# A change to a kernel

A Trainium2 kernel in Tile. Each change is traced through the code before it is run; then its result is given, and at the end why.

## The reference

~~~python
import jax, jax.numpy as jnp
from jax import lax
import numpy as np
D_MODEL = 2048
BATCH = 1
SEQ = 256
DEPTH = 1
N_SUB = 3
D_FF = 5632
POOL_WINDOWS = (2, 4, 8, 16)
POOL_GROUPS = len(POOL_WINDOWS)
POOL_GROUP_W = D_MODEL // 8
POOL_W = POOL_GROUPS * POOL_GROUP_W
HEAD_DIM = 64
N_HEADS = 16
N_KV_HEADS = 2
GQA_GROUP = N_HEADS // N_KV_HEADS
WINDOW = 128
BLK = 128
NUM_BUCKETS = 32
MAX_EXACT = NUM_BUCKETS // 2
REL_MAX_DIST = 128
EPS = 1e-6
NEG_INF = -1e30
IN_SPLITS = (POOL_W, N_HEADS * HEAD_DIM, N_KV_HEADS * HEAD_DIM, N_KV_HEADS * HEAD_DIM, D_MODEL, D_MODEL)
IN_W = sum(IN_SPLITS)
kernel_name = "hybrid_pool_swa_gated_macaron_block"
def rms_norm(x, g):
    xf = x.astype(jnp.float32)
    y = xf * lax.rsqrt(jnp.mean(xf * xf, axis=-1, keepdims=True) + EPS)
    return (y * g.astype(jnp.float32)).astype(x.dtype)
def modulate(h, shift, scale):
    return h * (1 + scale) + shift
def swiglu(h, w_gu, w_down):
    g, u = jnp.split(h @ w_gu, 2, axis=-1)
    return (jax.nn.silu(g) * u) @ w_down
def multiscale_pool(u, pool_mix, pool_scale):
    B, S, _ = u.shape
    uf = u.astype(jnp.float32).reshape(B, S, POOL_GROUPS, POOL_GROUP_W)
    cs = jnp.pad(jnp.cumsum(uf, axis=1), ((0, 0), (1, 0), (0, 0), (0, 0)))
    t1 = np.arange(1, S + 1)
    outs = []
    for gi, w in enumerate(POOL_WINDOWS):
        lo = np.maximum(t1 - w, 0)
        cnt = np.minimum(t1, w).astype(np.float32)[None, :, None]
        win_sum = cs[:, 1:, gi] - cs[:, lo, gi]
        outs.append(win_sum / cnt - uf[:, :, gi])
    pooled = jnp.stack(outs, axis=2).astype(u.dtype)
    mixed = jnp.einsum('bsgc,gcd->bsgd', pooled, pool_mix)
    return mixed.reshape(B, S, POOL_W) * pool_scale
def rel_bucket_band():
    ql = np.arange(BLK)[:, None]
    j = np.arange(2 * BLK)[None, :]
    n = np.clip(BLK + ql - j, 0, None)
    nf = np.maximum(n, 1).astype(np.float32)
    large = MAX_EXACT + (np.log(nf / MAX_EXACT) / np.log(REL_MAX_DIST / MAX_EXACT)
                         * (NUM_BUCKETS - MAX_EXACT)).astype(np.int32)
    large = np.minimum(large, NUM_BUCKETS - 1)
    return np.where(n < MAX_EXACT, n, large).astype(np.int32)
def band_mask(nb):
    qpos = (np.arange(nb)[:, None, None] * BLK + np.arange(BLK)[None, :, None])
    kpos = ((np.arange(nb)[:, None, None] - 1) * BLK + np.arange(2 * BLK)[None, None, :])
    dist = qpos - kpos
    return (dist >= 0) & (dist < WINDOW) & (kpos >= 0)
def swa_sink_attention(q, k, v, q_gain, k_gain, sinks, rel_bias):
    B, S = q.shape[:2]
    nb = S // BLK
    q = rms_norm(q, q_gain)
    k = rms_norm(k, k_gain)
    qb = q.reshape(B, nb, BLK, N_KV_HEADS, GQA_GROUP, HEAD_DIM)
    def band(t):
        tb = t.reshape(B, nb, BLK, N_KV_HEADS, HEAD_DIM)
        prev = jnp.pad(tb, ((0, 0), (1, 0), (0, 0), (0, 0), (0, 0)))[:, :nb]
        return jnp.concatenate([prev, tb], axis=2)
    kband, vband = band(k), band(v)
    logits = jnp.einsum('bnqkgd,bnjkd->bnkgqj', qb, kband).astype(jnp.float32) * (HEAD_DIM ** -0.5)
    bias = rel_bias.astype(jnp.float32)[rel_bucket_band()]
    bias = jnp.transpose(bias, (2, 0, 1)).reshape(N_KV_HEADS, GQA_GROUP, BLK, 2 * BLK)
    logits = logits + bias
    mask = band_mask(nb)[None, :, None, None]
    logits = jnp.where(mask, logits, NEG_INF)
    sink = jnp.broadcast_to(sinks.astype(jnp.float32).reshape(1, 1, N_KV_HEADS, GQA_GROUP, 1, 1),
                            logits.shape[:-1] + (1,))
    p = jax.nn.softmax(jnp.concatenate([logits, sink], axis=-1), axis=-1)[..., :-1]
    out = jnp.einsum('bnkgqj,bnjkd->bnqkgd', p.astype(v.dtype), vband)
    return out.reshape(B, S, N_HEADS * HEAD_DIM)
def setup_inputs(seed: int = 0) -> dict:
    key = jax.random.key(seed)
    ks = jax.random.split(key, 24)
    L = DEPTH
    def dense(k, shape, fan_in):
        return jax.random.normal(k, shape, jnp.float32) * (fan_in ** -0.5)
    def gain(k, shape, s=0.05):
        return 1.0 + s * jax.random.normal(k, shape, jnp.float32)
    return {
        "x": jax.random.normal(ks[0], (BATCH, SEQ, D_MODEL), jnp.float32),
        "c": jax.random.normal(ks[1], (BATCH, D_MODEL), jnp.float32),
        "w_ada": dense(ks[2], (L, D_MODEL, 3 * N_SUB * D_MODEL), D_MODEL),
        "b_ada": 0.02 * jax.random.normal(ks[3], (L, 3 * N_SUB * D_MODEL), jnp.float32),
        "g_ffn1": gain(ks[4], (L, D_MODEL)),
        "w_ffn1_gu": dense(ks[5], (L, D_MODEL, 2 * D_FF), D_MODEL),
        "w_ffn1_down": dense(ks[6], (L, D_FF, D_MODEL), D_FF),
        "g_mix": gain(ks[7], (L, D_MODEL)),
        "w_in": dense(ks[8], (L, D_MODEL, IN_W), D_MODEL),
        "pool_mix": dense(ks[9], (L, POOL_GROUPS, POOL_GROUP_W, POOL_GROUP_W), POOL_GROUP_W),
        "pool_scale": gain(ks[10], (L, POOL_W), 0.1),
        "w_pool_up": dense(ks[11], (L, POOL_W, D_MODEL), POOL_W),
        "q_gain": gain(ks[12], (L, HEAD_DIM)),
        "k_gain": gain(ks[13], (L, HEAD_DIM)),
        "sinks": jax.random.normal(ks[14], (L, N_HEADS), jnp.float32),
        "rel_bias": 0.5 * jax.random.normal(ks[15], (NUM_BUCKETS, N_HEADS), jnp.float32),
        "w_attn_up": dense(ks[16], (L, N_HEADS * HEAD_DIM, D_MODEL), N_HEADS * HEAD_DIM),
        "w_o": dense(ks[17], (L, D_MODEL, D_MODEL), D_MODEL),
        "g_ffn2": gain(ks[18], (L, D_MODEL)),
        "w_ffn2_gu": dense(ks[19], (L, D_MODEL, 2 * D_FF), D_MODEL),
        "w_ffn2_down": dense(ks[20], (L, D_FF, D_MODEL), D_FF),
    }
def reference(x, c, w_ada, b_ada, g_ffn1, w_ffn1_gu, w_ffn1_down, g_mix, w_in, pool_mix,
              pool_scale, w_pool_up, q_gain, k_gain, sinks, rel_bias, w_attn_up, w_o,
              g_ffn2, w_ffn2_gu, w_ffn2_down):
    B, S, D = x.shape
    split_idx = [int(s) for s in np.cumsum(IN_SPLITS)[:-1]]
    for l in range(DEPTH):
        mod = (jax.nn.silu(c) @ w_ada[l] + b_ada[l]).reshape(B, 3 * N_SUB, 1, D)
        h = modulate(rms_norm(x, g_ffn1[l]), mod[:, 0], mod[:, 1])
        x = x + 0.5 * mod[:, 2] * swiglu(h, w_ffn1_gu[l], w_ffn1_down[l])
        h = modulate(rms_norm(x, g_mix[l]), mod[:, 3], mod[:, 4])
        z = h @ w_in[l]
        u_pool, q, k, v, ga, gb = jnp.split(z, split_idx, axis=-1)
        y_pool = multiscale_pool(u_pool, pool_mix[l], pool_scale[l]) @ w_pool_up[l]
        y_attn = swa_sink_attention(
            q.reshape(B, S, N_HEADS, HEAD_DIM),
            k.reshape(B, S, N_KV_HEADS, HEAD_DIM),
            v.reshape(B, S, N_KV_HEADS, HEAD_DIM),
            q_gain[l], k_gain[l], sinks[l], rel_bias) @ w_attn_up[l]
        merged = jax.nn.sigmoid(ga) * y_pool + jax.nn.sigmoid(gb) * y_attn
        x = x + mod[:, 5] * (merged @ w_o[l])
        h = modulate(rms_norm(x, g_ffn2[l]), mod[:, 6], mod[:, 7])
        x = x + 0.5 * mod[:, 8] * swiglu(h, w_ffn2_gu[l], w_ffn2_down[l])
    return x
_drawn_inputs = setup_inputs
def setup_inputs(seed=0):
    import zlib
    import numpy as np
    out = dict(_drawn_inputs(seed))
    spreads = {}
    factors = {'g_ffn1': 2.735,
     'g_mix': 3.112,
     'q_gain': 8.0,
     'k_gain': 8.0,
     'sinks': 21.376,
     'g_ffn2': 3.079}
    for name, (base, spread) in spreads.items():
        noise = np.random.default_rng([zlib.crc32(name.encode()), seed]).standard_normal(out[name].shape)
        drawn = base * np.exp(spread * noise) if base else spread * noise
        out[name] = __import__('jax').numpy.asarray(drawn.astype(out[name].dtype))
    for name, factor in factors.items():
        out[name] = (out[name] * factor).astype(out[name].dtype)
    return out
~~~

## The kernel

This version passes the check below. Parts that the changes do not touch are left out, as marked.

~~~python
from collections import deque
from contextlib import ExitStack
import concourse.bass as bass
import concourse.tile as tile
from concourse import mybir
from concourse._compat import with_exitstack
from concourse.masks import make_identity
F32 = mybir.dt.float32
F32R = mybir.dt.float32r
BF16 = mybir.dt.bfloat16
AF = mybir.ActivationFunctionType
ALU = mybir.AluOpType
AX = mybir.AxisListType
P = 128
D = 2048
S = 256
T = S // P
DFF = 5632
KD = D // P
KF = DFF // P
NH, NKV, HD = 16, 2, 64
POOL_WINDOWS = (2, 4, 8, 16)
PW = 1024
GW = 256
EPS = 1e-6
NEG = -1e30
CW = 512
SW = 1024
NB = 32
TOE = 384
RAW = 6
T2 = 3
TAIL = 4
TA, TB = 5, 4
NS = 7
LAG = 2
ROOM = 2.6
@with_exitstack
def trunk_layer(ctx, tc, x, c, w_ada, b_ada, g_ffn1, w_ffn1_gu, w_ffn1_down, g_mix, w_in,
                pool_mix, pool_scale, w_pool_up, q_gain, k_gain, sinks, rel_bias, w_attn_up,
                w_o, g_ffn2, w_ffn2_gu, w_ffn2_down, pool_w, onehot, out):
    nc = tc.nc
    pool = lambda name, bufs=1, **kw: ctx.enter_context(tc.tile_pool(name=name, bufs=bufs, **kw))
    const = pool("const")
    sb = pool("sb")
    ps = pool("ps", space=bass.MemoryType.PSUM)
    dram = pool("dram", space=bass.MemoryType.DRAM)
    uid = [0]
    def nm(s):
        uid[0] += 1
        return f"{s}_{uid[0]}"
    def t_(shape, tag, bufs=1, dt=F32):
        return sb.tile(list(shape), dt, tag=tag, bufs=bufs, name=nm(tag))
    cur, rr, held = [0], [0], set()
    def bank_at(i, shape):
        return ps.tile(list(shape), F32, tag=f"bank{i}", name=nm("bank"))
    def bank(shape=(P, CW)):
        for _ in range(4):
            rr[0] = (rr[0] + 1) % 4
            i = (1 - cur[0]) * 4 + rr[0]
            if i not in held:
                return bank_at(i, shape)
        raise RuntimeError("no bank free in the written order")
    ident = const.tile([P, P], F32, name="ident")
    make_identity(nc, ident)
    ones_f = const.tile([P, P], F32, name="ones_f")
    nc.gpsimd.memset(ones_f, 1.0)
    ones = const.tile([P, P], F32R, name="ones")
    nc.vector.tensor_copy(ones, ones_f)
    x_sb = const.tile([P, T, D], F32, name="x_sb")
    KG, KB = 3 * KD + PW // P, 6 * KD
    gcol = const.tile([P, KG], F32, name="gcol")
    bcol = const.tile([P, KB], F32, name="bcol")
    psc = gcol[:, 3 * KD:]
    cs = const.tile([P, KD], F32, name="cs")
    ctx.enter_context(tc.manual_schedule())
    late, plan, pushed, done = deque(), {}, [0], [0]
    def turn_():
        for f in late.popleft():
            f()
        for f in plan.pop(done[0], ()):
            f()
        done[0] += 1
    def push(f):
        late.append([f])
        pushed[0] += 1
        while len(late) > LAG:
            turn_()
    def drain():
        while late:
            turn_()
    def at(n, f, first=False):
        fs = plan.setdefault(max(n, done[0]), [])
        fs.insert(0, f) if first else fs.append(f)
    ends = set()
    def hop(n, f, g):
        while n in ends:
            n += 1
        at(n, f)
        at(n + 1, g)
    def flush():
        drain()
        for n in sorted(plan):
            for f in plan.pop(n):
                f()
    busy, room = {}, {}
    def spread(n, m, cost):
        out, left = [], 0.0
        while len(out) < m:
            left = min(left, 2 * cost) + max(0.0, room.get(n, ROOM) - busy.get(n, 0.0))
            while left >= cost and len(out) < m:
                out.append(n)
                left -= cost
            n += 1
        return out
    def will(n, t):
        busy[n] = busy.get(n, 0.0) + t
    ada_v = w_ada[0].rearrange("(k p) n -> p k n", p=P)
    mcol = const.tile([P, 9, KD], F32, name="mcol")
    gates = {}
    def mod_col(j, b, c0):
        k, n = c0 // P, b.shape[1] // P
        d = t_([P, n, P], "t2", T2)
        nc.vector.tensor_tensor(d, b.rearrange("p (a q) -> p a q", a=n),
                                ident.unsqueeze(1).to_broadcast([P, n, P]), ALU.mult)
        m = mcol[:, j, k:k + n]
        nc.vector.tensor_reduce(m, d, AX.X, ALU.add)
        i, o = j // 3, j % 3
        bc = bcol[:, (2 * i + o) * KD + k:(2 * i + o) * KD + k + n]
        if o == 0:
            nc.vector.tensor_tensor(m, m, bc, ALU.add)
        else:
            nc.vector.scalar_tensor_tensor(out=m, in0=m, scalar=1.0, in1=bc, op0=ALU.add, op1=ALU.add)
            nc.vector.tensor_tensor(m, m, gcol[:, i * KD + k:i * KD + k + n], ALU.mult)
    def ada_plan(js, n0):
        def sums(j, c0, a, n, o):
            got = []
            def halves():
                hi, lo = t_([P, CW], "t2", T2, F32R), t_([P, CW], "t2", T2, F32R)
                nc.scalar.copy(hi, a[0][:, o:o + CW])
                nc.vector.tensor_tensor(lo, a[0][:, o:o + CW], hi.bitcast(F32), ALU.subtract)
                got.extend((hi, lo))
            def prod():
                got.append(bank())
                nc.tensor.matmul(got[2], ones, got[0], start=True, stop=False)
                nc.tensor.matmul(got[2], ones, got[1], start=False, stop=True)
            def use():
                if j % 3 == 2:
                    if j not in gates:
                        gates[j] = t_([P, D], "gate", 1)
                    nc.scalar.activation(gates[j][:, c0 + o:c0 + o + CW], got[2], AF.Copy, scale=1.0 if j == 5 else 0.5)
                else:
                    mod_col(j, got[2], c0 + o)
            at(n, halves)
            hop(n + 2, prod, use)
        for j, c0, a_w in js:
            a, r, nk = [], [], 2 * SW // a_w
            where = spread(n0, KD, 1.28 * a_w / SW)
            for kk, n in enumerate(where):
                def go(j=j, c0=c0, kk=kk, a=a, r=r, w=a_w, nk=nk):
                    if kk == 0:
                        a.append(t_([P, w], "acc", 2))
                        if j % 3 == 2:
                            nc.gpsimd.memset(a[0], 0.0)
                            nc.gpsimd.dma_start(a[0][0:1, :], b_ada[0:1, j * D + c0:j * D + c0 + w])
                    if kk % nk == 0:
                        r[:] = [t_([P, nk, w], "raw", RAW)]
                        nc.sync.dma_start(r[0], ada_v[:, kk:kk + nk, j * D + c0:j * D + c0 + w])
                    sc = cs[:, kk:kk + 1]
                    if kk == 0 and j % 3 != 2:
                        nc.vector.tensor_scalar_mul(a[0], r[0][:, 0, :], sc)
                    else:
                        nc.vector.scalar_tensor_tensor(out=a[0], in0=r[0][:, kk % nk, :], scalar=sc, in1=a[0],
                                                       op0=ALU.mult, op1=ALU.add)
                at(n, go)
                will(n, 1.28 * a_w / SW)
            n0 = n
            for i in range(a_w // CW):
                sums(j, c0, a, n + 1 + 2 * i, i * CW)
    class Set:
        def __init__(self, w, nk, cols, stat, flip=True, late=False):
            self.w, self.nk, self.stat = w, nk, stat
            c0, cw = self.cols = cols
            self.chunks = [(o, min(CW, cw - o)) for o in range(0, cw, CW)]
            self.flip, self.late, self.banks = flip, late, None
            if not late:
                self.take()
        def take(self):
            if self.flip:
                cur[0] = 1 - cur[0]
            if self.late:
                held.update(range(cur[0] * 4, cur[0] * 4 + 4))
                self.group = cur[0]
            self.banks = [[bank_at(cur[0] * 4 + 2 * t + i, (P, w)) for i, (_, w) in enumerate(self.chunks)]
                          for t in range(T)]
        def load(self, k0, n):
            c0, cw = self.cols
            raw = t_([P, n, cw], "raw", RAW)
            nc.sync.dma_start(raw, self.w[k0 * P:(k0 + n) * P, c0:c0 + cw].rearrange("(k p) n -> p k n", p=P))
            return raw
        def hi_half(self, raw_k):
            wh = t_([P, self.cols[1]], "wh", 3, F32R)
            nc.scalar.copy(wh, raw_k)
            return wh
        def slot(self, where):
            cw = self.cols[1]
            if where == "w":
                return t_([P, cw], "wh", 3, F32R), t_([P, cw], "wl", 3, F32R)
            if isinstance(where, str):
                where = t_([P, 2, cw], where, RAW if where == "raw" else 1, F32R)
            return where[:, 0, :], where[:, 1, :]
        def prep(self, k, raw_k, extra=False, fine=False, given=None):
            c0, cw = self.cols
            if given is not None:
                wh, wl = given, t_([P, cw], "wl", 3, F32R)
            else:
                wh, wl = self.slot("sg" if extra else "w")
            if given is None:
                nc.scalar.copy(wh, raw_k)
            step = CW if fine else cw
# ... lines 221 to 224 left out
        def mm(self, item, t, chunks=None, k0=0, k1=None, order=range(3)):
# ... lines 226 to 231 left out
            ch = [(i, slice(*self.chunks[i])) for i in range(len(self.chunks))]
            ch = [(i, slice(o.start, o.start + o.stop)) for i, o in ch if chunks is None or i in chunks]
            for q in order:
                a, w = terms[q]
                for i, o in ch:
                    nc.tensor.matmul(self.banks[t][i], a[:, sl], w[:, o], start=first and q == 0, stop=last and q == 2)
        def free(self, t, i):
            held.discard(self.group * 4 + 2 * t + i)
            return self.banks[t][i]
        def pushes(self, ka, kb, k0=0, k1=None, between=None):
            grp = min(2 * SW // self.cols[1], 4)
            for a in range(ka, kb, grp):
                raw = self.load(a, min(grp, kb - a))
                for k in range(a, min(a + grp, kb)):
                    item = self.prep(k, raw[:, k - a, :])
                    if between is not None and k == ka:
                        between()
                    push(lambda item=item: [self.mm(item, t, None, k0, k1) for t in range(T)])
    ssq = const.tile([P, T, 5], F32, name="ssq")
    nc.gpsimd.memset(ssq, 2 * EPS)
    st = const.tile([P, 8, T], F32, name="st")
    def sumsq(t, n):
        junk = t_([P, CW], "junk", 1, BF16)
        nc.scalar.activation(junk, x_sb[:, t, n * CW:(n + 1) * CW], AF.Square, scale=(D / 2) ** -0.5,
                             accum_out=ssq[:, t, n:n + 1])
    def rsqrt2(v2, s0, r0, a):
        nc.scalar.activation(s0, v2, AF.Sqrt, scale=0.5)
        nc.vector.reciprocal(r0, s0)
        if v2.shape[1] == 1:
            nc.vector.scalar_tensor_tensor(out=a, in0=v2, scalar=r0, in1=r0, op0=ALU.mult, op1=ALU.mult)
        else:
            nc.vector.tensor_tensor(a, r0, r0, ALU.mult)
            nc.vector.tensor_tensor(a, a, v2, ALU.mult)
        nc.vector.tensor_scalar(a, a, -0.25, 1.5, ALU.mult, ALU.add)
    def rstd(t):
        v2, s0, r0, a = (st[:, i, t:t + 1] for i in range(4))
        nc.vector.tensor_reduce(v2, ssq[:, t, :], AX.X, ALU.add)
        rsqrt2(v2, s0, r0, a)
    def scaled(n, t):
        xn = t_([P, CW], "t2", T2)
        nc.vector.tensor_scalar(xn, x_sb[:, t, n * CW:(n + 1) * CW], st[:, 2, t:t + 1], st[:, 3, t:t + 1],
                                ALU.mult, ALU.mult)
        return xn
    def h_T(xn):
        b = bank()
        for f in range(4):
            nc.tensor.transpose(b[:, f * P:(f + 1) * P], xn[:, f * P:(f + 1) * P], ident)
        return b
    def h_mod(b, n, t, jb, hh, hl, direct=False, dve=(0, 2)):
        h = t_([P, 4, P], "t2", T2)
        e = (slice(None), slice(4 * n, 4 * n + 4), slice(t * P, (t + 1) * P))
# ... lines 283 to 299 left out
    def new_h():
        return t_([P, KD, S], "hh", 1, F32R), t_([P, KD, S], "hl", 1, F32R)
    def split_stat(src, kept=None):
        cache, placed = {}, {}
        def halves(hi, lo, k, n):
            nc.scalar.copy(hi, src[:, k:k + n, :])
            nc.vector.tensor_tensor(lo, src[:, k:k + n, :], hi.bitcast(F32), ALU.subtract)
            return hi, lo
        def stat(k):
            ka = k - k % 2
            c = cache if kept is None or not 4 <= k < 4 + KD else kept[2]
            if ka not in c:
                n = min(2, src.shape[1] - ka)
                if ka in placed:
                    hl_ = placed[ka]
# ... lines 315 to 323 left out
    def residual(banks, c0, jgate, after, toks=range(T), chunks=range(2)):
        for t in toks:
            for i in chunks:
                cs_ = slice(c0 + i * CW, c0 + (i + 1) * CW)
                y = t_([P, CW], "t2", T2)
                nc.vector.tensor_tensor(y, banks[t][i], gates[jgate][:, cs_], ALU.mult)
                nc.vector.tensor_tensor(x_sb[:, t, cs_], x_sb[:, t, cs_], y, ALU.add)
                after(t, (c0 + i * CW) // CW)
    def sqrt_table():
        nc.scalar.activation(st[:, 6, 0:1], ssq[:, 1, 1:2], AF.Sqrt)
    def last_items(s, hh, hl):
# ... lines 335 to 339 left out
        for k, where in zip(range(k0, s.nk), ("w", "sg", two(hh[:, 8:16, :]), "raw", "w")):
            if k == k0 or (k - k0) % 2:
                raw, ka = s.load(k, 1 if k == k0 else 2), k
            wh, wl = s.slot(where)
            r = raw[:, k - ka, :]
            nc.scalar.copy(wh, r)
            nc.vector.tensor_tensor(wl, r, wh.bitcast(F32), ALU.subtract)
            items.append((k, wh, wl, s.stat(k)))
        return items
    def transition(s, c0, jgate, jb, nxt):
# ... lines 350 to 355 left out
        def hi(k, where):
            nx[k] = (k, *n.slot(where), n.stat(k))
            nc.scalar.copy(nx[k][1], raw[k // 2][:, k % 2, :])
        def lo(k):
            nc.vector.tensor_tensor(nx[k][2], raw[k // 2][:, k % 2, :], nx[k][1].bitcast(F32), ALU.subtract)
# ... lines 361 to 417 left out
        for q, o in enumerate((0, 1, 3, 5)):
            at(n0 + o, lambda: bs.append(h_T(xs[-1])))
            if q < 3:
                at(n0 + o, lambda q=q: xs.append(scaled(*rest[q + 1])))
            at(n0 + o + 1, lambda q=q: [None for _ in h_mod(bs[q], *rest[q], jb, hh, hl, False, (0,))], True)
            will(n0 + o, 0.55)
            will(n0 + o + 1, 1.1)
        return n, hh, hl
    def turn_T(src, f0, n, actT, at_blocks, at_moves):
        z = []
        def blocks(t):
            if not z:
                z.append(t_([P, T, n], "raw", RAW))
            nc.vector.transpose(z[0][:, t, :], (src() if callable(src) else src)[:, t, 0:n])
        def move(i, j):
            k, m = f0 // P, n // P
            nc.scalar.copy(actT[32 * j:32 * j + 32, k:k + m, :].rearrange("p k (t i r) -> p k t i r", t=T, i=4)[:, :, :, i, :],
                           z[0][32 * i:32 * i + 32].rearrange("p t (k j r) -> p k t j r", j=4, r=32)[:, :, :, j, :])
# ... lines 436 to 439 left out
    def ffn(w_gu, w_down, hh, hl, actT, f0, sg, g, jgate, after, js):
        stat = lambda k: (hh[:, k, :], hl[:, k, :])
        tk = [(t, i) for t in range(T) for i in range(2)]
        def silus(sg, banks):
            for t, i in tk:
                if i * CW < sg.shape[2]:
                    nc.scalar.activation(sg[:, t, i * CW:(i + 1) * CW], banks(t, i), AF.Silu)
        n, first = pushed[0], sg is not None
        if g is not None:
            n -= LAG
        for f in range(f0, DFF, SW):
            u = min(SW, DFF - f) / SW
            for i in range(KD * (1 if first else 2) - (TB if g is not None and f == f0 else 0)):
                room[n], busy[n] = ROOM * u, busy.get(n, 0.0) + 1.22 * u
                n += 1
            ends.update((n - 1, n - 1 - KD))
            first = False
            for i, v in enumerate((1.36, 1.36, 1.22, 1.22)):
                will(n - 1 + i * (2 if f + SW < DFF < f + 2 * SW and i > 1 else 1), v * u)
        ends.update((n + KF - 1, n + 2 * KF - TA - 1))
        for i in range(2 * KF):
            will(n + i, 1.22 + (0.34 if i < KF or not 4 <= i - KF < 4 + KD else 0.0))
        for i in range(4):
            will(n + KF - 1 + 2 * i, 1.36)
        ada_plan(js, pushed[0])
        while f0 < DFF:
            fw = min(SW, DFF - f0)
            if sg is None:
                s, g = g or Set(w_gu, KD, (f0, fw), stat, late=True), None
                s.pushes(TB + LAG if s.banks else 0, KD)
                sg = t_([P, T, fw], "sg", 1)
                late[-1].append(lambda s=s, sg=sg: silus(sg, s.free))
            s = Set(w_gu, KD, (DFF + f0, fw), stat, late=True)
            s.pushes(0, KD)
            def times(t, i, s=s, sg=sg):
                a = sg[:, t, i * CW:(i + 1) * CW]
                nc.vector.tensor_tensor(a, s.free(t, i), a, ALU.mult)
# ... lines 477 to 500 left out
    for i, g in enumerate((g_ffn1, g_mix, g_ffn2, pool_scale)):
        n = g.shape[1] // P
        nc.gpsimd.dma_start(grow[i * KD:i * KD + n, :], g[0].rearrange("(k p) -> k p", p=P))
    brow = t_([KB, P], "sl", 2)
# ... lines 505 to 507 left out
    rel = const.tile([NB + 1, NH], F32, name="rel")
    nc.gpsimd.memset(rel[NB:NB + 1, :], NEG)
    nc.gpsimd.dma_start(rel[0:NB, :], rel_bias)
    sink = const.tile([P, NH], F32, name="sink")
    nc.gpsimd.dma_start(sink, sinks[0:1, :].to_broadcast([P, NH]))
    gq = const.tile([P, 2], F32, name="gq")
# ... lines 514 to 516 left out
    flip = const.tile([P, P], F32, name="flip")
# ... lines 518 to 520 left out
    def ada_load(c0, w, k0):
        nk = SW // w
        raw = t_([P, nk, 2, w], "raw", RAW)
        for j in (1, 0):
            nc.sync.dma_start(raw[:, :, j, :], ada_v[:, k0:k0 + nk, j * D + c0:j * D + c0 + w])
        return raw
    def ada_acc(acc, r, kk, first):
        sc = cs[:, kk:kk + 1]
        if first:
            nc.vector.tensor_scalar_mul(acc, r, sc)
        else:
            nc.vector.scalar_tensor_tensor(out=acc, in0=r, scalar=sc, in1=acc, op0=ALU.mult, op1=ALU.add)
    def ada_col(k, n, j, sums):
        m = mcol[:, j, k:k + n]
        if j == 0:
            nc.vector.tensor_tensor(m, sums, bcol[:, k:k + n], ALU.add)
        else:
            nc.vector.scalar_tensor_tensor(out=m, in0=sums, scalar=1.0, in1=bcol[:, KD + k:KD + k + n],
                                           op0=ALU.add, op1=ALU.add)
            nc.vector.tensor_tensor(m, m, gcol[:, k:k + n], ALU.mult)
    def x_row(k, m=2):
        xn = t_([P, T, m * P], "t2", T2)
        for t in range(T):
            nc.scalar.activation(xn[:, t, :], x_sb[:, t, k * P:(k + m) * P], AF.Copy, scale=st[:, 4, t:t + 1])
        return xn
    def x_T(xn, b):
        for f in range(xn.shape[2] // P):
            for t in range(T):
                nc.tensor.transpose(b[:, f, t * P:(t + 1) * P], xn[:, t, f * P:(f + 1) * P], ident)
        return b
    def h_pair(b, k, m=2):
        h = t_([P, m, S], "t2", T2)
        for f in range(m):
            nc.scalar.activation(h[:, f, :], b[:, f, :], AF.Identity, scale=mcol[:, 1, k + f:k + f + 1],
                                 bias=mcol[:, 0, k + f:k + f + 1])
        nc.scalar.copy(hh[:, k:k + m, :], h)
        nc.vector.tensor_tensor(hl[:, k:k + m, :], h, hh[:, k:k + m, :].bitcast(F32), ALU.subtract)
    actT = t_([P, KF, S], "big", 1)
    region = lambda a: actT[:, a:a + 8, :].rearrange("p a b -> p (a b)").rearrange("p (t n) -> p t n", t=T)
    part = [region(a) for a in (0, 24, 8, 32, 16)] + [t_([P, T, SW], "gate", 1), t_([P, T, SW], "sg", 1)]
    cols = [(i // 2 * SW + (0 if i % 2 or i == NS - 1 else DFF), SW) for i in range(NS)]
    xT_sb = actT[:, 40:44, :]
    hh, hl = new_h()
# ... lines 564 to 570 left out
    def first_pe(kk, j):
        for a in range(2):
            nc.tensor.matmul(bsum[j][a], braw[kk // 4][:, kk % 4, j, a * P:(a + 1) * P], cs[:, kk:kk + 1],
                             start=kk == 0, stop=False)
    def first_dve(k0):
        for kk in range(k0 + 1, k0 + 4):
            ada_acc(acc0, braw[k0 // 4][:, kk - k0], kk, kk == 1)
# ... lines 578 to 605 left out
    for j in (1, 0):
        for kk in (13, 14, 15):
            ada_acc(acc0[:, j], braw[3][:, kk - 12, j], kk, False)
        first_pe(12, j)
        for a in range(2):
            nc.tensor.matmul(bsum[j][a], acc0[:, j, a * P:(a + 1) * P], ones_f[:, 0:1], start=False, stop=True)
    for j in (1, 0):
        for a in range(2):
# ... lines 614 to 616 left out
    def evac(i, k0, k1, s, t, c_):
# ... lines 618 to 623 left out
        if k1 == KD:
            if i % 2 or i == NS - 1:
                at(done[0] + 1, lambda a=a: nc.scalar.activation(a, a, AF.Silu))
            else:
# ... lines 628 to 630 left out
    for i, k0, k1 in segs:
        n0 += k1 - k0
        ends.add(n0 - 1)
        for n in range(n0 - k1 + k0, n0):
            will(n, 1.22)
            room[n] = 2.75
        for q in range(2):
            will(n0 - 1 + q, (1.36 if k0 else 0.0) + (1.36 if k1 == KD and i in (4, 2, 0) else 0.0))
            if k1 == KD and i in (4, 2, 0):
                will(n0 + 1 + q, 1.22)
    e = 0
    for k, n, need in ((2, 4, 14), (6, 4, 42), (10, 4, 70), (14, 2, 74)):
        nk = SW // (n * P)
        acc, raw, cost = [], [], 1.28 * n / 4
        def rows(kk, k=k, n=n, nk=nk, acc=acc, raw=raw):
            if kk == 0:
                acc.append(t_([P, 2, n * P], "acc", 2))
            if kk % nk == 0:
                raw[:] = [ada_load(k * P, n * P, kk)]
            ada_acc(acc[0], raw[0][:, kk % nk], kk, kk == 0)
        def end(k=k, n=n, acc=acc):
            b = bank((P, 2, n))
            for j in (1, 0):
                for a in range(n):
                    nc.tensor.matmul(b[:, j, a:a + 1], acc[0][:, j, a * P:(a + 1) * P], ones_f[:, 0:1],
                                     start=True, stop=True)
            for j in (1, 0):
                ada_col(k, n, j, b[:, j, :])
        where = [kk * 12 // KD for kk in range(KD)] if k == 2 else spread(max(e, 14), KD, cost)
        for kk in range(KD):
            at(where[kk], lambda rows=rows, kk=kk: rows(kk))
            will(where[kk], cost)
        e = where[-1] + 1
        assert e + 1 < need, (k, e, need)
        will(e, 0.4)
        will(e + 1, 0.65 * n // 2)
        at(e, end)
        q = k
        while q < k + n:
            m = 1 if q == k + n - 1 else 2
            if q < 6:
                at(e + (q > k + 1), lambda q=q, m=m: h_pair(xT_sb[:, q - 2:q - 2 + m, :], q, m))
            else:
                xn, o = [], (q - k) // 2
                at(e - 1 + o, lambda q=q, xn=xn, m=m: xn.append(x_row(q, m)))
                at(e + 1, lambda q=q, xn=xn, m=m: h_pair(x_T(xn[0], bank((P, m, S))), q, m))
            q += m
    cur[0] = 1
    n0 = 0
    for i, k0, k1 in segs:
# ... lines 681 to 698 left out
        for q, (t, c_) in enumerate((t, c_) for t in range(T) for c_ in range(2)):
            at(n0 + (q // 2 if k1 > 2 else 0), lambda i=i, k0=k0, k1=k1, s=s, t=t, c_=c_: evac(i, k0, k1, s, t, c_), True)
        if k1 == KD and i in (4, 2, 0):
            turn_T(part[i + 1], i // 2 * SW, SW, actT, lambda t: n0 + 2 + t, lambda q: n0 + 5 + q // 2 * (2 if i else 1))
    toe = dram.tile([NH, TOE], F32, name="toe")
# ... lines 704 to 706 left out
    def toe_prod():
        tb.append(bank((P, TOE)))
        nc.tensor.matmul(tb[0][:NH, :], rel, oh, start=True, stop=True)
    def toe_out():
        rt = t_([NH, TOE], "sl", 2)
        nc.vector.tensor_copy(rt, tb[0][:NH, :])
        nc.gpsimd.dma_start(toe, rt)
        nc.vector.tensor_scalar_mul(gq[:, 0:1], gq[:, 0:1], HD ** -0.5)
    hop(pushed[0] + 8, toe_prod, toe_out)
    s = ffn(w_ffn1_gu[0], w_ffn1_down[0], hh, hl, actT, NS // 2 * SW, part[NS - 1], None, 2, sumsq,
            [(j, c, SW) for j in (2, 4, 3) for c in (0, SW)] + [(7, 0, CW), (7, CW, CW)])
    WI = w_in[0]
    QO, KO, UO, GA, GB = PW, PW + NH * HD, 0, PW + NH * HD + 2 * NKV * HD, PW + NH * HD + 2 * NKV * HD + D
    sQ, hh, hl = transition(s, SW, 2, 3, lambda stat: Set(WI, KD, (QO, PW), stat, flip=False, late=True))
    hstat2 = lambda k: (hh[:, k, :], hl[:, k, :])
    big = t_([P, KF * S], "big", 1)
    def carve(o, *shape):
        n = 1
        for s_ in shape:
            n *= s_
        assert o + n <= KF * S
        a = big[:, o:o + n]
        if len(shape) == 2:
            return a.rearrange("p (a b) -> p a b", b=shape[1])
        return a.rearrange("p (a b c) -> p a b c", b=shape[1], c=shape[2])
    q_sb = carve(0, T, PW)
    mixT = carve(0, 8, S)
    attnT = carve(2048, 8, S)
    u_sb = carve(4096, T, PW)
    kv_sb = carve(6144, T, 256)
    bias = carve(6144, 2, S)
    qT = carve(6656, 8, S)
    kT = carve(8704, NKV, S)
    vR = carve(9216, T, P)
    lg = carve(9472, 4, TOE)
    poolw = carve(9472, 4, TOE)
    sa_ = carve(4096, T, SW)
    mT = carve(6144, KD, S)
    n0 = pushed[0] - LAG
    nQ, nK = n0, n0 + KD - TB
    nU = nK + KD
    G = [nU + KD]
    Y, B, A = [], [], []
    for half_ in range(2):
        Y.append(G[-1] + KD)
        B.append(Y[-1] + 8)
        A.append(B[-1] + KD)
        G.append(A[-1] + 8)
    W0 = G.pop()
    W1 = W0 + KD
    first = [nK, nU, *G, *Y, *B, *A, W0, W1, W1 + KD - TA]
    ends.update(n - 1 for n in first)
    for n in range(nQ, W1 + KD - TA):
        u = 0.26 if nK <= n < nU else 1.0
        room[n] = ROOM * u
        will(n, 1.22 * u)
        if any(a <= n < a + 8 for a in Y + A) or n >= W0:
            will(n, 0.34)
    def do(n, cost, f):
        at(n, f)
        will(n, cost)
    NQK = NH + NKV
    qs = const.tile([P, 6, T, NQK], F32, name="qs")
    def qk_sums(t, o, src, h0, nh):
        w = nh * HD
        sq = t_([P, w], "t2", T2)
        nc.vector.tensor_tensor(sq, src[:, t, o:o + w], src[:, t, o:o + w], ALU.mult)
        nc.vector.tensor_reduce(qs[:, 0, t, h0:h0 + nh], sq.rearrange("p (h d) -> p h d", d=HD), AX.X, ALU.add)
    def qk_root():
        nc.vector.tensor_scalar(qs[:, 1], qs[:, 0], 2.0 / HD, 2 * EPS, ALU.mult, ALU.add)
        nc.scalar.activation(qs[:, 2], qs[:, 1], AF.Sqrt, scale=0.5)
    def qk_rsqrt():
        r0, a = qs[:, 3], qs[:, 4]
        nc.vector.reciprocal(r0, qs[:, 2])
        nc.vector.tensor_tensor(a, r0, r0, ALU.mult)
        nc.vector.tensor_tensor(a, a, qs[:, 1], ALU.mult)
        nc.vector.tensor_scalar(a, a, -0.25, 1.5, ALU.mult, ALU.add)
        nc.vector.tensor_tensor(qs[:, 5], r0, a, ALU.mult)
    def qk_scale(t):
        q3 = q_sb[:, t, :].rearrange("p (h d) -> p h d", d=HD)
        nc.vector.tensor_tensor(q3, q3, qs[:, 5, t, 0:NH].unsqueeze(2).to_broadcast([P, NH, HD]), ALU.mult)
        k3 = kv_sb[:, t, 0:P].rearrange("p (h d) -> p h d", d=HD)
        nc.vector.tensor_tensor(k3, k3, qs[:, 5, t, NH:NQK].unsqueeze(2).to_broadcast([P, NKV, HD]), ALU.mult)
    def with_bank(n, shape, f, g):
        b = []
        hop(n, lambda: (b.append(bank(shape)), f(b[0])), lambda: g(b[0]))
    def pair_T(n, src, f0, dst):
        def f(b):
            for a in range(2):
                for t in range(T):
                    nc.tensor.transpose(b[:, (2 * a + t) * P:(2 * a + t + 1) * P], src(t, f0 + a), ident)
        with_bank(n, (P, CW), f, lambda b: dst(f0, b))
    for t in range(T):
        do(nU + 1 + 2 * t, 1.4, lambda t=t: qk_sums(t, 0, q_sb, 0, 8))
        do(nU + 2 + 2 * t, 1.4, lambda t=t: qk_sums(t, CW, q_sb, 8, 8))
        do(nU + 5, 0.4, lambda t=t: qk_sums(t, 0, kv_sb, NH, NKV))
    do(nU + 5, 0.2, qk_root)
    do(nU + 6, 0.9, qk_rsqrt)
    for t in range(T):
        do(nU + 7 + t, 1.4, lambda t=t: qk_scale(t))
    def q_dst(f0, b):
        nc.scalar.activation(qT[:, f0:f0 + 2, :].rearrange("p a b -> p (a b)"), b, AF.Copy, scale=gq[:, 0:1])
    for a in range(0, 8, 2):
        pair_T(nU + 9 + a // 4, lambda t, f: q_sb[:, t, f * P:(f + 1) * P], a, q_dst)
    kds = t_([P, NKV, T, 2, HD], "sl", 2)
    def k_twice():
        for kv in range(NKV):
            for t in range(T):
                for r in range(2):
                    nc.vector.tensor_copy(kds[:, kv, t, r, :], kv_sb[:, t, kv * HD:(kv + 1) * HD])
    def k_turn(b):
        for kv in range(NKV):
            for t in range(T):
                o = kv * S + (T - 1 - t) * P
                nc.tensor.matmul(b[:, o:o + P], kds[:, kv, t].rearrange("p a b -> p (a b)"), flip, start=True, stop=True)
    def v_turn(b):
        for t in range(T):
            nc.tensor.matmul(b[:, t * P:(t + 1) * P], flip, kv_sb[:, t, P:2 * P], start=True, stop=True)
    do(nU + 9, 0.9, k_twice)
    with_bank(nU + 11, (P, CW), k_turn,
              lambda b: nc.scalar.activation(kT.rearrange("p a b -> p (a b)"), b, AF.Copy, scale=gq[:, 1:2]))
    with_bank(nU + 12, (P, S), v_turn, lambda b: nc.scalar.copy(vR.rearrange("p a b -> p (a b)"), b))
    pT_ = []
    def pool_prod(a):
        def f(b):
            if not pT_:
                pT_.append(t_([P, 8, S], "sg", 1))
            g = a // 2
            for f_ in range(2):
                lhs = lambda t: u_sb[:, t, (a + f_) * P:(a + f_ + 1) * P]
                nc.tensor.matmul(b[:, f_, :], lhs(0), poolw[:, g, 0:S], start=True, stop=False)
                nc.tensor.matmul(b[:, f_, P:S], lhs(1), poolw[:, g, S:TOE], start=False, stop=True)
        return f
    pm = []
    def pm_load():
        pm.append(t_([P, 8, GW], "raw", RAW))
        nc.sync.dma_start(pm[0], pool_mix[0].rearrange("g (k p) d -> p (g k) d", p=P))
    def mix_prod(a):
        def f(b):
            g, dd = a // 2, a % 2
            for k in range(2):
                nc.tensor.matmul(b, pm[0][:, 2 * g + k, dd * P:(dd + 1) * P], pT_[0][:, 2 * g + k, :],
                                 start=k == 0, stop=k == 1)
        return f
    at(nQ + 4, lambda: nc.sync.dma_start(poolw, pool_w.rearrange("g p n -> p g n")))
    at(G[0], pm_load)
    for a in range(0, 8, 2):
        with_bank(G[0] + 1 + a // 4, (P, 2, S), pool_prod(a),
                  lambda b, a=a: nc.vector.tensor_copy(pT_[0][:, a:a + 2, :], b))
        will(G[0] + 2 + a // 4, 0.7)
    for a in range(8):
        with_bank(G[0] + 4 + a // 2, (P, S), mix_prod(a),
                  lambda b, a=a: nc.scalar.activation(mixT[:, a, :], b, AF.Copy, scale=psc[:, a:a + 1]))
    am = const.tile([P, 2, 6, 2, 2], F32, name="am")
    spans = ((0, S), (S, TOE))
    pT = []
    def heads(n, g):
# ... lines 864 to 866 left out
        def logits(i):
            def f(b):
                r = slice(i * HD, (i + 1) * HD)
                nc.tensor.matmul(b[:, 0:S], qT[r, g, P:2 * P], kT[r, kv, :], start=True, stop=True)
                nc.tensor.matmul(b[:, S:TOE], qT[r, g, 0:P], kT[r, kv, P:2 * P], start=True, stop=True)
            return f
        def add(i):
            def f(b):
                nc.vector.tensor_tensor(l[:, i, 0:S], b[:, 0:S], bias[:, i, :], ALU.add)
                nc.vector.tensor_tensor(l[:, i, S:TOE], b[:, S:TOE], bias[:, i, 0:P], ALU.add)
            return f
        def top():
            for blk, (a, e) in enumerate(spans):
                nc.vector.tensor_reduce(m[:, blk, :], l[:, :, a:e], AX.X, ALU.max)
                nc.vector.tensor_tensor(m[:, blk, :], m[:, blk, :], snk, ALU.max)
                nc.vector.tensor_tensor(es[:, blk, :], snk, m[:, blk, :], ALU.subtract)
            nc.vector.tensor_scalar_mul(ng, m, -1.0)
        def exps():
            nc.scalar.activation(es, es, AF.Exp)
            for i in range(2):
                for blk, (a, e) in enumerate(spans):
                    nc.scalar.activation(l[:, i, a:e], l[:, i, a:e], AF.Exp, bias=ng[:, blk, i:i + 1],
                                         accum_out=sm[:, blk, i:i + 1])
        def over():
            nc.vector.tensor_tensor(dn, sm, es, ALU.add)
            nc.vector.reciprocal(rc, dn)
            for i in range(2):
                for blk, (a, e) in enumerate(spans):
                    nc.vector.tensor_scalar_mul(l[:, i, a:e], l[:, i, a:e], rc[:, blk, i:i + 1])
        def turn(i):
            def f(b):
                for c_ in range(3):
                    nc.tensor.transpose(b[:, c_ * P:(c_ + 1) * P], l[:, i, c_ * P:(c_ + 1) * P], ident)
            return f
        def turned(i):
            def f(b):
                if g % 2 == i == 0:
                    pT[:] = [t_([P, 3, 4, P], "sg", 1)]
                nc.scalar.copy(pT[0][:, :, 2 * (g % 2) + i, :], b.rearrange("p (g q) -> p g q", g=3))
            return f
        at(n - 1, lambda: nc.sync.dma_start(bias, bass.AP(tensor=toe[:].tensor, offset=toe[:].offset + h0 * TOE,
                                                          ap=[[1, P], [TOE, 2], [1, S]])))
        for i in range(2):
            with_bank(n, (P, TOE), logits(i), add(i))
        will(n + 1, 1.4)
        do(n + 2, 1.5, top)
        at(n + 3, exps)
        do(n + 4, 1.2, over)
        for i in range(2):
            with_bank(n + 5, (P, TOE), turn(i), turned(i))
        if g % 2 == 0:
            return
        def out_prod(blk):
            def f(b):
                for hf in range(2):
                    r = slice(hf * HD, (hf + 1) * HD)
                    vs = slice(kv * HD, (kv + 1) * HD)
                    if blk:
                        nc.tensor.matmul(b[r], vR[:, 1, vs], pT[0][:, 0, hf::2, :], start=True, stop=False)
                        nc.tensor.matmul(b[r], vR[:, 0, vs], pT[0][:, 1, hf::2, :], start=False, stop=True)
                    else:
                        nc.tensor.matmul(b[r], vR[:, 0, vs], pT[0][:, 2, hf::2, :], start=True, stop=True)
            return f
        for blk in range(2):
            with_bank(n + 7, (P, 2, P), out_prod(blk),
                      lambda b, blk=blk: nc.vector.tensor_copy(attnT[:, g - 1:g + 1, blk * P:(blk + 1) * P], b))
        will(n + 8, 0.8)
    for half_ in range(2):
        for q in range(2):
            will(B[half_] - 1 + q, 1.4)
            if half_ == 0:
                will(A[0] + 11 + q, 1.22)
        for q in range(4):
            will(A[half_] + 7 + q, 1.4)
    for q in range(4):
        will(W1 - 1 + 2 * q, 1.4)
    for g, n in enumerate((3, 7, 10, 14, 17, 21, 25, 28)):
        heads(G[0] + n, g)
    ada_plan([(j, c, SW) for j in (5, 6) for c in (0, SW)] + [(7, SW, SW)], nQ)
    tk = [(t, i) for t in range(T) for i in range(2)]
    def copies(s, dst, e):
        for t in range(T):
            for i, (o, w) in enumerate(s.chunks):
                at(e + t, lambda t=t, i=i, o=o, w=w: nc.scalar.copy(dst[:, t, o:o + w], s.free(t, i)), True)
    sQ.pushes(TB + LAG, KD)
    copies(sQ, q_sb, nK - 1)
    s = Set(WI, KD, (KO, 256), hstat2, late=True)
    s.pushes(0, KD)
    copies(s, kv_sb, nU - 1)
    s = Set(WI, KD, (UO, PW), hstat2, late=True)
    s.pushes(0, KD)
    copies(s, u_sb, G[0] - 1)
    def sig(s, e, dst):
        for q, (t, i) in enumerate(tk):
            at(e + q // 2, lambda t=t, i=i: nc.scalar.activation(dst()[:, t, i * CW:(i + 1) * CW], s.free(t, i), AF.Sigmoid), True)
    for half_ in range(2):
        c0 = half_ * SW
        s = Set(WI, KD, (GA + c0, SW), hstat2, late=True)
        s.pushes(0, KD)
        sig(s, Y[half_] - 1, lambda: sa_)
        s = Set(w_pool_up[0], 8, (c0, SW), split_stat(mixT), late=True)
        s.pushes(0, 8)
        def pooled(t, i, s=s):
            a = sa_[:, t, i * CW:(i + 1) * CW]
            nc.vector.tensor_tensor(a, s.free(t, i), a, ALU.mult)
        for q, (t, i) in enumerate(tk):
            at(B[half_] - 1 + q // 2, lambda t=t, i=i, f=pooled: f(t, i), True)
        s = Set(WI, KD, (GB + c0, SW), hstat2, late=True)
        s.pushes(0, KD)
        sgb = []
        def sgb_(sgb=sgb):
            if not sgb:
                sgb.append(t_([P, T, SW], "sg", 1))
            return sgb[0]
        sig(s, A[half_] - 1, sgb_)
        s = Set(w_attn_up[0], 8, (c0, SW), split_stat(attnT), late=True)
        s.pushes(0, 8)
        def merged(t, i, s=s, sgb=sgb):
            o = slice(i * CW, (i + 1) * CW)
            a = sgb[0][:, t, o]
            nc.vector.tensor_tensor(a, s.free(t, i), a, ALU.mult)
            nc.vector.tensor_tensor(a, a, sa_[:, t, o], ALU.add)
        e = A[half_] + 7
        for q in range(4):
            at(e + q, lambda q=q, f=merged: f(q % 2, q // 2), True)
        if half_ == 0:
            turn_T(lambda sgb=sgb: sgb[0], 0, SW, mT, lambda t: e + 4 + t, lambda q: e + 7 + q // 2)
        else:
            for f in range(0, 8, 2):
                pair_T(e + 3 + f // 4 * 2, lambda t, f_, sgb=sgb: sgb[0][:, t, f_ * P:(f_ + 1) * P], f,
                       lambda f_, b: nc.scalar.copy(mT[:, 8 + f_:10 + f_, :].rearrange("p a b -> p (a b)"), b))
# ... lines 998 to 1006 left out
    def store(t, n):
        nc.gpsimd.dma_start(ov[:, t, n * CW:(n + 1) * CW], x_sb[:, t, n * CW:(n + 1) * CW])
    g, hh, hl = transition(s, SW, 5, 6, lambda stat: Set(w_ffn2_gu[0], KD, (0, SW), stat, flip=False, late=True))
    actT = t_([P, KF, S], "big", 1)
    s = ffn(w_ffn2_gu[0], w_ffn2_down[0], hh, hl, actT, 0, None, g, 8, store, [(8, 0, SW), (8, SW, SW)])
    flush()
    items = last_items(s, *new_h())
    def end(t, a, e):
        o = slice(SW + a, SW + e)
        y = t_([P, e - a], "t2", T2)
        nc.vector.tensor_tensor(y, s.banks[t][a // CW][:, a % CW:a % CW + e - a], gates[8][:, o], ALU.mult)
        nc.vector.tensor_tensor(x_sb[:, t, o], x_sb[:, t, o], y, ALU.add)
        nc.sync.dma_start(ov[:, t, o], x_sb[:, t, o])
# ... lines 1020 to 1024 left out
_INS = ['x', 'c', 'w_ada', 'b_ada', 'g_ffn1', 'w_ffn1_gu', 'w_ffn1_down', 'g_mix', 'w_in', 'pool_mix',
        'pool_scale', 'w_pool_up', 'q_gain', 'k_gain', 'sinks', 'rel_bias', 'w_attn_up', 'w_o',
        'g_ffn2', 'w_ffn2_gu', 'w_ffn2_down']
_OUTS = [((1, S, D), 'float32')]
# ... lines 1029 to 1048 left out
def kernel(**inputs):
# ... lines 1050 to 1053 left out
    from concourse.bass_utils import run_bass_kernel_spmd as _run
    nc = _bacc.Bacc("TRN2", target_bir_lowering=False, num_devices=1)
    arrays, args = {}, []
    for name in _INS:
        a = _np.ascontiguousarray(inputs[name])
        arrays[f"in_{name}_dram"] = a
        args.append(nc.dram_tensor(f"in_{name}_dram", a.shape, _mybir.dt.from_np(a.dtype), kind="ExternalInput").ap())
    for name, a in zip(("pool_w", "onehot"), _shape_constants()):
        arrays[f"const_{name}_dram"] = a
        args.append(nc.dram_tensor(f"const_{name}_dram", a.shape, _mybir.dt.from_np(a.dtype), kind="ExternalInput").ap())
    for i, (shape, dtype) in enumerate(_OUTS):
        dt = _mybir.dt.from_np(_np.dtype(dtype))
        args.append(nc.dram_tensor(f"out_{i}_dram", shape, dt, kind="ExternalOutput").ap())
# ... lines 1067 to 1071 left out
~~~

## The check

Each version is built for the chip and then run in the instruction-level simulator with its race detector on. The run must end, and the outputs must be finite and agree with the reference within bounds. A version can fail by a data race, a semaphore race, a deadlock, NaN or inf, wrong values, a read of memory that it has not written, or a refusal by the build. The simulator fills memory that was never written with NaN and refuses most reads of bytes that still belong to an earlier tile. Tile gives a tile its slot at its first write; tiles of one tag take their slots in the order in which the code first writes them, while other ready work may be reordered; a deadlock over slots is found when the kernel is built. The race detector takes semaphore waits and drains, with what follows from them, as order. Queue order serves between TensorE's matmuls and transposes, except in the row-tile case below; on another engine it does not order a compute instruction's write after an earlier compute instruction's read, whatever the distance. It also counts as data races, when nothing orders them, two engines on one PSUM bank and 32-partition quadrant, reads included; two matmuls from different row tiles of one tiling mode into one bank and quadrant; and two Pool instructions in which different Q7 cores both read or both write the same 16 partitions, the cores being counted from each operand's start partition. A wait on an engine's compute instruction covers its earlier compute instructions. Most reads of SBUF or PSUM bytes last written under another tensor's name are refused, padding included.

## Change 1, to the kernel above

~~~diff
--- before.py
+++ after.py
@@ -94,7 +94,7 @@
         fs.insert(0, f) if first else fs.append(f)
     ends = set()
     def hop(n, f, g):
-        while n in ends:
+        while n in ends or n + 1 in ends:
             n += 1
         at(n, f)
         at(n + 1, g)
~~~

### Trace

1. The diff has one hunk, in `hop`: `while n in ends` becomes `while n in ends or n + 1 in ends`. A hop places `f` at turn n and `g` at n + 1. A hop starting one turn before an end now moves by two turns. The PSUM tags `bank0`..`bank7` and the order of SBUF accesses through hops are touched; no shape, tag or size changes.

2. Which hops move? In the middle section `first = [nK, nU, *G, *Y, *B, *A, ...]` and `ends.update(n - 1 for n in first)`. With G0 = G[0]: Y0 = G0+16, B0 = G0+24, A0 = G0+40. Ends relative to G0 are therefore -1, 15, 23, 39, and so on. The q, k and v hops start at nU+9 to nU+12, which is G0-7 to G0-4, and do not move. The pool hops at G0+1 and G0+2 and the mix hops at G0+4 to G0+7 do not move either.

3. Heads start at `(3, 7, 10, 14, 17, 21, 25, 28)`. First trip, g=0, n=3: logits at 3, add at 4, `top` at 5; unmoved. Middle trip, g=3, n=14: 14 is not an end but 15 is, so n becomes 15, an end, then 16. Logits run at G0+16 and add at G0+17. Last trip, g=7, n=28: unmoved. Other moved hops of the heads are out_prod of g=1 (14 to 16) and turn of g=4 (22 to 24). Turn of g=2 goes 15 to 16 under either rule.

4. Does anything tied to the logits hop stay fixed? `do(n + 2, 1.5, top)` remains at G0+16, `at(n + 3, exps)` at 17 and `do(n + 4, 1.2, over)` at 18. Thus `top` for g=3 is written at turn 16, before `add` at turn 17. In turn 17 `add` was appended before `exps`, so exps sees the new logits with the old maximum.

5. What does `top` read? It reads `l`, whose definition is left out; the printed `lg = carve(9472, 4, TOE)` is the apparent storage. `poolw` covers the same bytes of `big` and is loaded at nQ+4; earlier heads then write exponentials and probabilities there. The bytes are thus initialised and belong to the same tile, so a never-written read is not indicated. Tile's dependencies follow the written order, so no race arises: the stale read is simply ordered first.

6. Is a stale maximum harmless, since softmax is shift-invariant? Only without overflow. `top` gives max(stale value, sink). Stale probabilities are at most 1, and sinks are about 21 times a normal draw. With q and k gains near 8, each normalised vector has length near 64; q·k/8 has standard deviation near 64. Across 128 keys per row, maxima near 160, with some well above 200, are normal. `nc.scalar.activation(l..., AF.Exp, bias=ng...)` then takes exp of more than 88 in many rows, which is inf in fp32. `accum_out` becomes inf, `reciprocal` gives 0, and inf times 0 is NaN in `over`. The Trainium skill's ScalarE page gives fp32 arithmetic, with +Inf kept as a special result, so nothing clamps it.

7. A second fault: the bias load for g=4 is `at(n - 1)`, or G0+16, into the single `bias` carve. Add for g=3 at G0+17 consequently receives the biases of heads 8 and 9. That alone would give finite wrong values.

8. Can the build deadlock first? Turn 16 now holds out_prod(g1), turn(g2) and logits(g3): six `bank()` calls on four banks. `sig` frees two at 15 and two at 16, placed first, so the RuntimeError is not met. The fifth and sixth PE writes wait for out_prod's vector copies at 17. Those follow `wl` preparation for item 19, whose slot needs the matmul of item 16, which is already earlier on PE. No cycle follows from these lines.

9. For ada sums, `halves` of the second chunk may precede the moved `prod` of the first, with tag `t2` at 3 slots. A two-turn shift needs matmuls only up to items already prepared under LAG = 2. If such a shifted sum fell exactly on turn 16, behind the full banks, a cycle would be possible; its turn depends on `spread` and left-out lines.

10. Weighing: the misplaced `top` for g=3 is certain and data-driven overflow follows for these gains; the slot cycle is only possible, and the bias swap is masked by the overflow. The forecast is inf, then NaN, in the attention of heads 6 and 7, spreading to the outputs.

Verdict before the run: it produces NaN or inf (chance of passing: 4 in 100).

### Result

The version produced NaN or inf.

~~~text
NonfiniteError: dt.float32@big_1131_6186_set+10240:[[11264, 128], [1, 256]]_acted has 1104 nonfinite elements, 3.369140625%
~~~

## Trying a fix

Steps 4 and 6 found it. Offset 10240 is 9472 + 2·384, the third `lg` row: likely head 6's first span for g=3, in the Exp. 1104 of 32768 elements gives 3.369140625%. Starting g=3 at 13 keeps its hop beside `top` and the bias loads; other moved hops stay ordered.

~~~diff
--- before.py
+++ after.py
@@ -941,5 +941,5 @@
     for q in range(4):
         will(W1 - 1 + 2 * q, 1.4)
-    for g, n in enumerate((3, 7, 10, 14, 17, 21, 25, 28)):
+    for g, n in enumerate((3, 7, 10, 13, 17, 21, 25, 28)):
         heads(G[0] + n, g)
     ada_plan([(j, c, SW) for j in (5, 6) for c in (0, SW)] + [(7, SW, SW)], nQ)
~~~

Under the changed rule, 13 is free: load at 12 follows g=2's add at 11; logits run at 13, add at 14, `top` at 15. Load for g=4 at 16 follows that add. Turn 18 and product 20 follow g=2's `pT` allocation at 17, and turn 16 needs four head banks, not six. The changed `busy` totals may shift `ada_plan` slightly, leaving a small slot risk. Chance of passing: 89 in 100.

The patched version passed the check.

The run confirms that starting g=3 at 13 removes the non-finite values; the patched version was not run on a chip. The patch cures the fault and keeps the changed rule in `hop` whole. It gives up one turn of the gap between g=2 and g=3, and no longer lets the rule move the g=3 logits. `top`, `exps` and `over` still sit at fixed offsets, so a later start just before an end would slip again. The reading of `lg` rests on a left-out line.

## Why change 1 failed

The deciding rule comes from the code: a softmax maximum must be taken after the logits it bounds. Before the change, 14 was not itself an end, so `add` came one turn ahead of `top`; nothing else tied the two together. A chip would be harmed too: the order is fixed by the written code, and the Trainium skill's ScalarE page (Activation LUTs) says exp overflows far positive.

The trace in hindsight. The real cause was reached, and in step 6 the closing reason is unsound: the page's +Inf special result is for an infinite input, and the page does speak of clamping out-of-range inputs, so the support is its statement that exp overflows far positive. Steps 3 and 4 decided it. Step 6's overflow is borne out at the activation; its later NaN in `over` was not reached. Step 5's guess that `l` lies in `lg` is borne out by the message's offset. Step 7's bias swap follows from the printed turns, with heads 8 and 9 resting on the left-out `h0`; the patched version lacks it, since `add` for g=3 runs at 14 and the load for g=4 stays at 16. The result settles the deadlock doubts of steps 8 and 9 as not met, though their closings rested partly on left-out `prep` and on the unknown turns from `spread`.

To carry over. When a placement rule shifts only paired steps, list every step placed at a fixed offset from the same start and check, for each start that moves, that its readers still come after the shifted writer and that single buffers are not reloaded first.
